# Projection pacing, weight-ring order, sample-phase schedule marks and the last expert fetches of the decoder-step kernel

A Trainium2 kernel in raw Bass, reviewed for correctness before it was run.

## The reference

~~~python
import math
import jax, jax.numpy as jnp
from jax import lax
import numpy as np
D_MODEL = 1024
BATCH = 1
SEQ = 512
DEPTH = 1
DEC_BATCH = 8
DEC_SEQ = 4
PAST_LEN = 1024
PAGE_SIZE = 128
D_CONV = D_MODEL // 2
CONV_W = 31
N_HEADS = 16
HEAD_DIM = D_MODEL // N_HEADS
N_KV_HEADS = 4
KV_GROUP = N_HEADS // N_KV_HEADS
IDX_HEADS = 8
IDX_DIM = 64
TOPK_MAX = 256
Q_BLOCK = 128
ROPE_THETA = 500000.0
ROPE_FRAC = 4
PEER_HEADS = 8
PEER_NKEYS = 128
PEER_N_EXPERTS = PEER_NKEYS * PEER_NKEYS
PEER_DQ = 128
PEER_TOPK = 16
PEER_BLOCK = 128
ALPHA = (2.0 * DEPTH) ** 0.25
BETA = (8.0 * DEPTH) ** -0.25
LN_EPS = 1e-5
kernel_name = 'gated_conformer_dsa_peer_decoder_step'
def _proj_layout():
    sizes = (2 * D_CONV, N_HEADS * HEAD_DIM, N_KV_HEADS * HEAD_DIM, N_KV_HEADS * HEAD_DIM,
             IDX_HEADS * IDX_DIM, IDX_DIM, IDX_HEADS, D_MODEL, D_MODEL)
    pts, acc = [], 0
    for s in sizes[:-1]:
        acc += s
        pts.append(acc)
    return sizes, pts
def layer_norm(x, g, b):
    xf = x.astype(jnp.float32)
    mu = jnp.mean(xf, axis=-1, keepdims=True)
    var = jnp.mean(jnp.square(xf - mu), axis=-1, keepdims=True)
    return ((xf - mu) * lax.rsqrt(var + LN_EPS) * g + b).astype(x.dtype)
def partial_rope(x, pos):
    d = x.shape[-1]
    r = d // ROPE_FRAC
    half = r // 2
    inv = jnp.power(ROPE_THETA, -jnp.arange(half, dtype=jnp.float32) / half)
    ang = pos.astype(jnp.float32)[:, None] * inv
    cos = jnp.cos(ang)[:, None, :]
    sin = jnp.sin(ang)[:, None, :]
    x1 = x[..., :half].astype(jnp.float32)
    x2 = x[..., half:r].astype(jnp.float32)
    rot = jnp.concatenate([x1 * cos - x2 * sin, x2 * cos + x1 * sin], axis=-1)
    return jnp.concatenate([rot.astype(x.dtype), x[..., r:]], axis=-1)
def glu(z):
    a, b = jnp.split(z, 2, axis=-1)
    return a * jax.nn.sigmoid(b)
def project_inputs(x, pos, w_in):
    N, T, _ = x.shape
    _, pts = _proj_layout()
    z = jnp.einsum('ntd,dc->ntc', x, w_in)
    glu_in, q, k, v, qi, ki, wi, g_conv, g_attn = jnp.split(z, pts, axis=-1)
    u = glu(glu_in)
    q = partial_rope(q.reshape(N, T, N_HEADS, HEAD_DIM), pos)
    k = partial_rope(k.reshape(N, T, N_KV_HEADS, HEAD_DIM), pos)
    v = v.reshape(N, T, N_KV_HEADS, HEAD_DIM)
    qi = partial_rope(qi.reshape(N, T, IDX_HEADS, IDX_DIM), pos)
    ki = partial_rope(ki[:, :, None, :], pos)[:, :, 0, :]
    return u, q, k, v, qi, ki, wi, g_conv, g_attn
def conformer_conv(u, prev, conv_w, conv_b, conv_ln_g, conv_ln_b, w_conv_out):
    full = jnp.concatenate([prev, u], axis=1)
    y = lax.conv_general_dilated(full, conv_w[:, None, :], window_strides=(1,), padding='VALID',
                                 dimension_numbers=('NWC', 'WIO', 'NWC'),
                                 feature_group_count=D_CONV) + conv_b
    y = jax.nn.silu(layer_norm(y, conv_ln_g, conv_ln_b))
    out = jnp.einsum('ntc,cd->ntd', y, w_conv_out)
    return out, full[:, -(CONV_W - 1):]
def indexer_scores(qi, wi, ki):
    s = jax.nn.relu(jnp.einsum('nqhd,nld->nqhl', qi, ki).astype(jnp.float32))
    w = wi.astype(jnp.float32) * (IDX_HEADS * IDX_DIM) ** -0.5
    return jnp.einsum('nqh,nqhl->nql', w, s)
def select_keys(score, qpos, topk):
    kpos = jnp.arange(score.shape[-1], dtype=jnp.int32)
    adm = kpos[None, None, :] <= qpos[None, :, None]
    top_s, idx = lax.top_k(jnp.where(adm, score, -jnp.inf), topk)
    return idx, jnp.isfinite(top_s)
def sparse_attend(q, ks, vs, valid):
    N, tq = q.shape[:2]
    qg = q.reshape(N, tq, N_KV_HEADS, KV_GROUP, HEAD_DIM)
    s = jnp.einsum('nqhgd,nqkhd->nqhgk', qg, ks).astype(jnp.float32) * HEAD_DIM ** -0.5
    s = jnp.where(valid[:, :, None, None, :], s, -jnp.inf)
    p = jax.nn.softmax(s, axis=-1)
    o = jnp.einsum('nqhgk,nqkhd->nqhgd', p.astype(vs.dtype), vs)
    return o.reshape(N, tq, N_HEADS * HEAD_DIM)
_gather_rows = jax.vmap(lambda a, i: jnp.take(a, i, axis=0))
def attn_prompt(q, k, v, qi, ki, wi):
    N, T = q.shape[:2]
    topk = min(TOPK_MAX, T // 4)
    nb = T // Q_BLOCK
    pos = jnp.arange(T, dtype=jnp.int32)
    def blocks(a):
        return a.reshape((N, nb, Q_BLOCK) + a.shape[2:]).swapaxes(0, 1)
    def body(xs):
        qb, qib, wib, pb = xs
        idx, valid = select_keys(indexer_scores(qib, wib, ki), pb, topk)
        return sparse_attend(qb, _gather_rows(k, idx), _gather_rows(v, idx), valid)
    o = lax.map(body, (blocks(q), blocks(qi), blocks(wi), pos.reshape(nb, Q_BLOCK)))
    return o.swapaxes(0, 1).reshape(N, T, N_HEADS * HEAD_DIM)
def attn_sample(q, k_new, v_new, qi, ki_new, wi, cache_k, cache_v, cache_kidx, page_table):
    N, tq = q.shape[:2]
    past = page_table.shape[1] * PAGE_SIZE
    L = past + tq
    topk = min(TOPK_MAX, L // 4)
    ki_past = cache_kidx[page_table].reshape(N, past, IDX_DIM)
    ki_all = jnp.concatenate([ki_past, ki_new.astype(ki_past.dtype)], axis=1)
    qpos = past + jnp.arange(tq, dtype=jnp.int32)
    idx, valid = select_keys(indexer_scores(qi, wi, ki_all), qpos, topk)
    in_past = (idx < past)[..., None, None]
    pidx = jnp.minimum(idx, past - 1)
    n_idx = jnp.arange(N, dtype=jnp.int32)[:, None, None]
    phys = page_table[n_idx, pidx // PAGE_SIZE]
    slot = pidx % PAGE_SIZE
    nidx = jnp.clip(idx - past, 0, tq - 1)
    ks = jnp.where(in_past, cache_k[phys, slot], _gather_rows(k_new, nidx))
    vs = jnp.where(in_past, cache_v[phys, slot], _gather_rows(v_new, nidx))
    return sparse_attend(q, ks, vs, valid)
def peer_ffn(x2, peer_w_query, peer_keys1, peer_keys2, peer_u, peer_v):
    n = x2.shape[0]
    qh = jnp.einsum('nd,dhk->nhk', x2, peer_w_query)
    q1, q2 = qh[..., :PEER_DQ // 2], qh[..., PEER_DQ // 2:]
    s1 = jnp.einsum('nhk,hmk->nhm', q1, peer_keys1).astype(jnp.float32)
    s2 = jnp.einsum('nhk,hmk->nhm', q2, peer_keys2).astype(jnp.float32)
    t1, i1 = lax.top_k(s1, PEER_TOPK)
    t2, i2 = lax.top_k(s2, PEER_TOPK)
    cand = (t1[..., :, None] + t2[..., None, :]).reshape(n, PEER_HEADS, PEER_TOPK * PEER_TOPK)
    cidx = (i1[..., :, None] * PEER_NKEYS + i2[..., None, :]).reshape(n, PEER_HEADS, PEER_TOPK * PEER_TOPK)
    ts, j = lax.top_k(cand, PEER_TOPK)
    eidx = jnp.take_along_axis(cidx, j, axis=-1)
    g = jax.nn.softmax(ts, axis=-1)
    u = peer_u[eidx]
    v = peer_v[eidx]
    a = jax.nn.gelu(jnp.einsum('nd,nhed->nhe', x2, u).astype(jnp.float32), approximate=False)
    return jnp.einsum('nhe,nhed->nd', (g * a).astype(v.dtype), v)
def merge_and_channel_mix(x, conv_out, attn_out, g_conv, g_attn, w_out, ln1_g, ln1_b,
                          peer_w_query, peer_keys1, peer_keys2, peer_u, peer_v, ln2_g, ln2_b, blocked):
    m = jax.nn.sigmoid(g_conv) * conv_out + jax.nn.sigmoid(g_attn) * attn_out
    h = layer_norm(ALPHA * x + jnp.einsum('ntd,de->nte', m, w_out), ln1_g, ln1_b)
    N, T, D = h.shape
    h2 = h.reshape(N * T, D)
    fn = lambda hb: peer_ffn(hb, peer_w_query, peer_keys1, peer_keys2, peer_u, peer_v)
    if blocked:
        f = lax.map(fn, h2.reshape(-1, PEER_BLOCK, D)).reshape(N * T, D)
    else:
        f = fn(h2)
    return layer_norm(ALPHA * h + f.reshape(N, T, D), ln2_g, ln2_b)
def setup_inputs(seed: int = 0) -> dict:
    key = jax.random.key(seed)
    ks = jax.random.split(key, 24)
    n_pages = PAST_LEN // PAGE_SIZE
    n_used = DEC_BATCH * n_pages
    n_pool = n_used + max(1, n_used // 4)
    nrm = lambda k, shape: jax.random.normal(k, shape, dtype=jnp.float32)
    sizes, _ = _proj_layout()
    col_scale = jnp.concatenate([jnp.full((s,), sc, dtype=jnp.float32) for s, sc in
                                 zip(sizes, (1.0, 1.0, 1.0, BETA, 1.0, 1.0, 1.0, 1.0, 1.0))])
    page_table = jax.random.permutation(ks[0], n_pool)[:n_used].reshape(DEC_BATCH, n_pages).astype(jnp.int32)
    return {
        'x_prompt': nrm(ks[1], (BATCH, SEQ, D_MODEL)),
        'x_sample': nrm(ks[2], (DEC_BATCH, DEC_SEQ, D_MODEL)),
        'cache_k': nrm(ks[3], (n_pool, PAGE_SIZE, N_KV_HEADS, HEAD_DIM)),
        'cache_v': nrm(ks[4], (n_pool, PAGE_SIZE, N_KV_HEADS, HEAD_DIM)) * BETA,
        'cache_kidx': nrm(ks[5], (n_pool, PAGE_SIZE, IDX_DIM)),
        'state_conv': nrm(ks[6], (DEC_BATCH, CONV_W - 1, D_CONV)) * 0.5,
        'page_table': page_table,
        'w_in': nrm(ks[7], (D_MODEL, sum(sizes))) * D_MODEL ** -0.5 * col_scale,
        'conv_w': nrm(ks[8], (CONV_W, D_CONV)) * CONV_W ** -0.5,
        'conv_b': nrm(ks[9], (D_CONV,)) * 0.01,
        'conv_ln_g': 1.0 + 0.05 * nrm(ks[10], (D_CONV,)),
        'conv_ln_b': 0.01 * nrm(ks[11], (D_CONV,)),
        'w_conv_out': nrm(ks[12], (D_CONV, D_MODEL)) * D_CONV ** -0.5 * BETA,
        'w_out': nrm(ks[13], (D_MODEL, D_MODEL)) * D_MODEL ** -0.5 * BETA,
        'ln1_g': 1.0 + 0.05 * nrm(ks[14], (D_MODEL,)),
        'ln1_b': 0.01 * nrm(ks[15], (D_MODEL,)),
        'peer_w_query': nrm(ks[16], (D_MODEL, PEER_HEADS, PEER_DQ)) * D_MODEL ** -0.5,
        'peer_keys1': nrm(ks[17], (PEER_HEADS, PEER_NKEYS, PEER_DQ // 2)) * (PEER_DQ // 2) ** -0.5,
        'peer_keys2': nrm(ks[18], (PEER_HEADS, PEER_NKEYS, PEER_DQ // 2)) * (PEER_DQ // 2) ** -0.5,
        'peer_u': nrm(ks[19], (PEER_N_EXPERTS, D_MODEL)) * D_MODEL ** -0.5,
        'peer_v': nrm(ks[20], (PEER_N_EXPERTS, D_MODEL)) * BETA,
        'ln2_g': 1.0 + 0.05 * nrm(ks[21], (D_MODEL,)),
        'ln2_b': 0.01 * nrm(ks[22], (D_MODEL,)),
    }
def reference(x_prompt, x_sample, cache_k, cache_v, cache_kidx, state_conv, page_table,
              w_in, conv_w, conv_b, conv_ln_g, conv_ln_b, w_conv_out, w_out, ln1_g, ln1_b,
              peer_w_query, peer_keys1, peer_keys2, peer_u, peer_v, ln2_g, ln2_b):
    yp, ys = x_prompt, x_sample
    for _ in range(DEPTH):
        T = yp.shape[1]
        pos_p = jnp.arange(T, dtype=jnp.int32)
        u, q, k_p, v_p, qi, kidx_p, wi, gc, ga = project_inputs(yp, pos_p, w_in)
        prev0 = jnp.zeros((yp.shape[0], CONV_W - 1, D_CONV), u.dtype)
        conv_o, conv_p = conformer_conv(u, prev0, conv_w, conv_b, conv_ln_g, conv_ln_b, w_conv_out)
        attn_o = attn_prompt(q, k_p, v_p, qi, kidx_p, wi)
        yp = merge_and_channel_mix(yp, conv_o, attn_o, gc, ga, w_out, ln1_g, ln1_b, peer_w_query,
                                   peer_keys1, peer_keys2, peer_u, peer_v, ln2_g, ln2_b, True)
        past = page_table.shape[1] * PAGE_SIZE
        pos_s = past + jnp.arange(ys.shape[1], dtype=jnp.int32)
        u, q, k_s, v_s, qi, kidx_s, wi, gc, ga = project_inputs(ys, pos_s, w_in)
        conv_o, conv_s = conformer_conv(u, state_conv.astype(u.dtype), conv_w, conv_b, conv_ln_g,
                                        conv_ln_b, w_conv_out)
        attn_o = attn_sample(q, k_s, v_s, qi, kidx_s, wi, cache_k, cache_v, cache_kidx, page_table)
        ys = merge_and_channel_mix(ys, conv_o, attn_o, gc, ga, w_out, ln1_g, ln1_b, peer_w_query,
                                   peer_keys1, peer_keys2, peer_u, peer_v, ln2_g, ln2_b, False)
    return (yp, ys, k_p, v_p, kidx_p, conv_p, k_s, v_s, kidx_s, conv_s)
_drawn_inputs = setup_inputs
def setup_inputs(seed=0):
    import zlib
    import numpy as np
    out = dict(_drawn_inputs(seed))
    spreads = {}
    factors = {'conv_b': 4.539, 'conv_ln_b': 6.29, 'ln2_b': 5.67}
    for name, (base, spread) in spreads.items():
        noise = np.random.default_rng([zlib.crc32(name.encode()), seed]).standard_normal(out[name].shape)
        drawn = base * np.exp(spread * noise) if base else spread * noise
        out[name] = __import__('jax').numpy.asarray(drawn.astype(out[name].dtype))
    for name, factor in factors.items():
        out[name] = (out[name] * factor).astype(out[name].dtype)
    return out
~~~

## The kernel before

This version passed the check below.

Parts that the change does not touch are left out, as marked.

~~~python
from contextlib import ExitStack
import numpy as np
import concourse.bass as bass
from concourse import mybir
F32 = mybir.dt.float32
U32 = mybir.dt.uint32
I32 = mybir.dt.int32
ALU = mybir.AluOpType
ACT = mybir.ActivationFunctionType
AX = mybir.AxisListType
P = 128
D_MODEL = 1024
SEQ = 512
N_TILES = SEQ // P
DEC_BATCH, DEC_SEQ = 8, 4
N_SAMPLE = DEC_BATCH * DEC_SEQ
N_TOKENS = SEQ + N_SAMPLE
PAST_LEN, PAGE = 1024, 128
N_PAGES = PAST_LEN // PAGE
N_POOL = 80
D_CONV, CONV_W = 512, 31
N_HEADS, HEAD_DIM, N_KV = 16, 64, 4
KV_GROUP = N_HEADS // N_KV
D_KV = N_KV * HEAD_DIM
IDX_HEADS, IDX_DIM = 8, 64
ROPE_THETA, ROPE_DIM = 500000.0, 16
TOPK_PROMPT = min(256, SEQ // 4)
L_SAMPLE = PAST_LEN + DEC_SEQ
TOPK_SAMPLE = min(256, L_SAMPLE // 4)
PEER_HEADS, PEER_NKEYS, PEER_DQ, PEER_TOPK = 8, 128, 128, 16
SLOTS = PEER_HEADS * PEER_TOPK
ALPHA = 2.0 ** 0.25
LN_EPS = 1e-5
ATT_SCALE = HEAD_DIM ** -0.5
IDX_SCALE = (IDX_HEADS * IDX_DIM) ** -0.5
KC = D_MODEL // P
CC = D_CONV // P
MASKED = -1.0e30
TAKEN = -3.0e38
TAKEN_LIMIT = -2.0e38
Z_A, Z_B = 0, D_CONV
Z_Q = Z_B + D_CONV
Z_K = Z_Q + N_HEADS * HEAD_DIM
Z_QI = Z_K + D_KV
Z_KI = Z_QI + IDX_HEADS * IDX_DIM
Z_V = Z_KI + IDX_DIM
Z_WI = Z_V + D_KV
Z_GC = Z_WI + IDX_HEADS
Z_GA = Z_GC + D_MODEL
Z_COLS = Z_GA + D_MODEL
N_ROT = (Z_V - Z_Q) // HEAD_DIM
HEAD_AT = [(2 * (i // 8) + i % 2) * KV_GROUP + i // 2 % KV_GROUP for i in range(N_HEADS)]
BLK = 512
N_BLK = Z_COLS // BLK
BLK_REST = Z_COLS - N_BLK * BLK
RING = 4
CONV_PARAMS = CONV_W + 3
QB = 2 * DEC_SEQ
# ... lines 59 to 61 left out
def _build(nc, io, ctx):
# ... lines 63 to 77 left out
    def sb(name, cols, parts=P, dt=F32):
        return ctx.enter_context(nc.sbuf_tensor(name, [parts, cols], dt))
# ... lines 80 to 103 left out
    U_COLS = CC * (P + CONV_W - 1)
# ... lines 105 to 122 left out
    bank = [ctx.enter_context(nc.psum_tensor(f"bank{i}", [P, BLK], F32)) for i in range(4)]
    acc = ctx.enter_context(nc.psum_tensor("acc", [P, D_MODEL], F32))
    wide = ctx.enter_context(nc.psum_tensor("wide", [P, D_MODEL], F32))
    s_bank = bank[0:2]
    t_bank = bank[2:4]
    zs = nc.dram_tensor("z_rows", (N_TILES + 1, P, Z_COLS), F32, kind="Internal").ap()
    att_s = nc.dram_tensor("att_sample", (DEC_BATCH, P, HEAD_DIM), F32, kind="Internal").ap()
    e_s = nc.dram_tensor("e_sample", (N_SAMPLE, SLOTS), U32, kind="Internal").ap()
    g_s = nc.dram_tensor("g_sample", (N_SAMPLE, SLOTS), F32, kind="Internal").ap()
    h_s = nc.dram_tensor("h_sample", (N_SAMPLE, D_MODEL), F32, kind="Internal").ap()
# ... lines 133 to 191 left out
    def sem(name):
        return ctx.enter_context(nc.semaphore(name))
# ... lines 194 to 303 left out
    K_COLS = L_SAMPLE
    kv_buf = w_query[:, :].rearrange("p (i n) -> p i n", i=2)
    smp_k = [kv_buf[:, i, 0:2 * PAST_LEN].rearrange("p (j n) -> p j n", j=2) for i in range(2)]
    smp_v = [kv_buf[:, i, 2 * PAST_LEN:].rearrange("p (t n) -> p t n", t=N_PAGES) for i in range(2)]
# ... lines 308 to 326 left out
    smp_choose = queries[0:N_SAMPLE, 2816:3072]
    smp_sel = smp_choose.rearrange("p (b n) -> p b n", b=DEC_BATCH)
    smp_causal = small[0:N_SAMPLE, 168:168 + DEC_SEQ]
    smp_wi = small[0:N_SAMPLE, 160:168]
    smp_stat = small[:, 176:190]
    smp_acc3 = conv_acc[:, 0:CC * N_SAMPLE].rearrange("p (c b n) -> p c b n", c=CC, b=DEC_BATCH)
    smp_acc = conv_acc[:, 0:CC * N_SAMPLE].rearrange("p (c n) -> p c n", c=CC)
    page_s = small[0:1, 192:192 + DEC_BATCH * N_PAGES].bitcast(I32)
    def wait_apart(eng, semaphore, value):
        eng.wait_ge(semaphore, value)
        eng.sem_inc(passed, 1)
    S_T = N_TILES
    block = ctx.enter_context(nc.Block())
    GROUPS = 9
    LAG = 6
    N_STEPS = SLOTS + LAG
    N_GROUPS_B = 2 * (N_BLK + 1)
    Q_SLOTS = SLOTS // 4
    PROJ_EARLY = PROJ_TAIL = 0.48
    AT_IDX, AT_TOPK, AT_ATT, AT_TAIL, AT_PEER = 0.05, 0.09, 0.20, 0.48, 0.71
    HEAD_STEP = (AT_TAIL - AT_ATT) / N_HEADS
    AT_S_SUM, AT_S_TOPK, AT_S_ATT, AT_S_TAIL, AT_S_END = 0.05, 0.27, 0.58, 1.14, 1.7
    S_IDX_STEP = (AT_S_TOPK - AT_S_SUM) / DEC_BATCH
    S_ATT_STEP = (AT_S_TAIL - AT_S_ATT) / (DEC_BATCH + 0.2)
    LAST = N_TILES - 1
    def is_tile(v, *tiles):
        return isinstance(v, int) and v in tiles
    DVE_FROM = int(AT_S_ATT * N_STEPS) - LAG
    V_SLOTS = {LAST - 1: SLOTS, LAST: SLOTS, S_T: Q_SLOTS}
    dve_slots = {LAST - 1: [s for s in range(DVE_FROM, SLOTS) if s % 2], LAST: list(range(1, SLOTS, 2)), S_T: []}
    pe_slots = {v: [s for s in range(n) if s not in dve_slots[v]] for v, n in V_SLOTS.items()}
    def on_pe(v, s):
        return not is_tile(v, *V_SLOTS) or s in pe_slots[v]
    def number(v, s):
        return (pe_slots[v] if on_pe(v, s) else dve_slots[v]).index(s) if is_tile(v, *V_SLOTS) else s
    def summed_before(v):
        if is_tile(v, LAST, S_T):
            return (LAST - 1) * SLOTS + sum(len(pe_slots[k]) for k in range(LAST - 1, v))
        return v * SLOTS
    def added_before(v):
        return sum(len(dve_slots[k]) for k in range(LAST - 1, v))
    PER_TILE = 16 * SLOTS // RING
    def home(v, s):
        if not is_tile(v, LAST, S_T):
            return v_ring, s % RING, v_in, v * PER_TILE + (s // RING * 16 + 16)
        place = s // 2 % RING
        landed = s // 2 // RING * 16 + 16 + (PER_TILE // 2 if v == S_T else 0)
        if s % 2:
            return u_ring, place, u_in, N_TILES * PER_TILE + landed + (Q_SLOTS * 16 // RING if v == S_T else 0)
        return v_ring, place, v_in, LAST * PER_TILE + landed
    def conv_at(x, n):
        return x if n == P else AT_S_TOPK + 0.04 + (x - AT_TAIL) * 2.5
    def tail_at(x, n):
        return x if n == P else AT_S_TAIL + (x - 0.54) * (AT_S_END - AT_S_TAIL) / (1.0 - 0.54)
    def group_at(g, last=1.0, lead=0):
        x = max(g - lead, 0) / (N_GROUPS_B - lead)
        marks = ((0, 0), (PROJ_EARLY, AT_TAIL), (PROJ_TAIL, AT_PEER), (2, AT_PEER + (last - AT_PEER) * (2 - PROJ_TAIL) / (1 - PROJ_TAIL)))
        for (x0, at0), (x1, at1) in zip(marks, marks[1:]):
            if x < x1:
                return at0 + (at1 - at0) * (x - x0) / (x1 - x0) + 0.001 * min(g, lead)
    half_at = {}
    for k in range(2, 2 * N_BLK + 2):
        half_at[max(int(group_at(k - 1, 0.95) * N_STEPS) + 2, max(half_at, default=0) + 1)] = k
    class Strand:
        def __init__(self, pieces):
            self.pieces = pieces
            self.at = next(pieces, None)
        def step(self):
            self.at = next(self.pieces, None)
    def weave(front, slots, upto=None):
        while slots.at is not None or (front.at is not None and (upto is None or front.at < upto)):
            if slots.at is None or (front.at is not None and front.at < slots.at and (upto is None or front.at < upto)):
                front.step()
            else:
                slots.step()
    def nothing():
        return Strand(iter(()))
    @block.sync
    def _(sp):
        sp.dma_start(page_s[:, :], io["page_table"]).then_inc(table_in, 16)
        sp.dma_start(xT_a, io["xT_a"]).then_inc(xT_in, 16)
        for r in range(2):
            sp.dma_start(w_ring[:, r], io["w_in"][r]).then_inc(w_in[r], 16)
        with sp.Fori(1, N_BLK // 2) as i:
            for r in range(2):
                sp.wait_ge(projected, i * 2 + (r - 1))
                sp.dma_start(w_ring[:, r], io["w_in"][i * 2 + r]).then_inc(w_in[r], 16)
        sp.dma_start(xT_b, io["xT_b"]).then_inc(xT_b_in, 16)
        sp.wait_ge(projected, N_BLK - 1)
        sp.dma_start(w_ring[:, 0, :, 0:BLK_REST], io["w_in_rest"]).then_inc(w_in[0], 16)
        for k in range(2):
            sp.wait_ge(z_stored[k], 16 * (N_BLK // 2 + 1) + 16 * (k < 1))
        def tile_loads(t, n):
            sp.wait_ge(routed, t + 1)
            sp.dma_start(zt[0:n, :], zs[t, 0:n, :]).then_inc(z_loaded, 16)
            sp.dma_start(rope[0:n, :], io["rope"][t, 0:n, :]).then_inc(z_loaded, 16)
        def norm_loads(t, n, x_rows):
            sp.wait_ge(hu_ready, t + 1)
            sp.dma_start(h_t[0:n, :], x_rows).then_inc(x_in, 16)
            sp.dma_start(ln_gb[0:n], io["ln1"].partition_broadcast(n)).then_inc(x_in, 16)
        def front(t):
            tile_loads(t, P)
            sp.dma_start(causal[:, :], io["causal"][t]).then_inc(z_loaded, 16)
            sp.wait_ge(u_ready, t + 1)
            sp.dma_start(io["conv_prompt"], zt[P - (CONV_W - 1):P, Z_A:Z_A + D_CONV]).then_inc(rows_out, 16)
            sp.wait_ge(roped, t + 1)
            sp.dma_start(io["k_prompt"][t], zt[:, Z_K:Z_K + D_KV]).then_inc(rows_out, 16)
            sp.dma_start(io["v_prompt"][t], zt[:, Z_V:Z_V + D_KV]).then_inc(rows_out, 16)
            sp.dma_start(io["kidx_prompt"][t], zt[:, Z_KI:Z_KI + IDX_DIM]).then_inc(rows_out, 16)
# ... lines 436 to 444 left out
        def page(b, j):
            at = b * N_PAGES + j
            return sp.value_load(page_s[0:1, at:at + 1], min_val=0, max_val=N_POOL - 1)
        def index_pages(b):
            pages = [page(b, j) for j in range(N_PAGES)]
# ... lines 450 to 454 left out
        def front_sample():
# ... lines 456 to 478 left out
            for b in range(2, DEC_BATCH):
                yield AT_S_SUM + (b - 1) * S_IDX_STEP
                index_pages(b)
            yield AT_S_TOPK + 0.01
            sp.wait_ge(rows_out, 64 * N_TILES + 80)
            sp.wait_ge(t_copied, N_TILES * GROUPS + 5)
            sp.dma_start(smp_vnew, zs[S_T, 0:n, Z_V:Z_V + D_KV].rearrange("(b q) n -> q b n", q=DEC_SEQ)).then_inc(vnew_in, 16)
            for b in range(DEC_BATCH):
                if b >= 2:
                    yield AT_S_ATT + (b - 1.2) * S_ATT_STEP
                pages = [page(b, j) for j in range(N_PAGES)]
                if b >= 2:
# ... lines 491 to 494 left out
                if b >= 2:
                    yield AT_S_ATT + (b - 1.0) * S_ATT_STEP
                    sp.wait_ge(s_pv, b)
                for j in range(N_PAGES):
# ... lines 499 to 506 left out
            sp.wait_ge(s_pv, DEC_BATCH + 1)
            sp.dma_start(w_query[:, :], io["w_query"]).then_inc(w_query_in, 16)
            sp.wait_ge(s_o, DEC_BATCH + 1)
            sp.dma_start(att_s[DEC_BATCH - 1], smp_o).then_inc(s_rows, 16)
            sp.wait_ge(s_rows, 16 * DEC_BATCH + 16)
            for b in range(DEC_BATCH):
                rows = att_s[b].rearrange("(h q) d -> q h d", q=QB)[0:DEC_SEQ]
                dst = zt[b * DEC_SEQ:(b + 1) * DEC_SEQ, Z_Q:Z_Q + D_MODEL].rearrange("q (h d) -> q h d", h=N_HEADS)
                sp.dma_start(dst, rows).then_inc(scratch_in, 16)
            norm_loads(S_T, n, io["x_rows"][S_T, 0:n, :])
        front(0)
        sp.wait_ge(projected_b, N_GROUPS_B)
        for j in range(2):
            sp.dma_start(xT_c[j], io[f"xT_c{j}"]).then_inc(xT_c_in, 16)
        sp.wait_ge(z_stored_b, 16 * N_GROUPS_B)
        front(1)
        sp.wait_ge(z_stored_c, 16 * N_GROUPS_B)
        with sp.Fori(1, N_TILES - 1) as t:
            front(t + 1)
            finish(t - 1, P, summed_before(t) + RING, io["y_prompt"][t - 1])
        sample = Strand(front_sample())
        weave(sample, nothing(), 1.0)
        finish(N_TILES - 2, P, summed_before(N_TILES - 1) + RING, io["y_prompt"][N_TILES - 2])
        weave(sample, nothing())
        n = N_SAMPLE
        sp.wait_ge(routed, S_T + 2)
# ... lines 533 to 538 left out
        for k in range(4):
            rows, cols = slice(n * k, n * (k + 1)), slice(Q_SLOTS * k, Q_SLOTS * (k + 1))
            sp.dma_start(e_u[rows, 0:Q_SLOTS], e_s[:, cols]).then_inc(scratch_in, 16)
            sp.dma_start(g_u[rows, 0:Q_SLOTS], g_s[:, cols]).then_inc(scratch_in, 16)
            sp.dma_start(h_u[rows, :], h_s).then_inc(scratch_in, 16)
        finish(N_TILES - 1, P, summed_before(S_T) + RING, io["y_prompt"][N_TILES - 1])
        finish(S_T, n, summed_before(S_T) + Q_SLOTS + RING, io["y_sample"])
        sp.wait_ge(y_stored, 16 * (N_TILES + 2))
        sp.wait_ge(rows_out, 64 * N_TILES + 80)
    @block.gpsimd
    def _(pool):
        for dst in (uT, kT, kiT, vrows):
            nc.gpsimd.memset(dst, 0.0).then_inc(s_zero, 1)
        nc.gpsimd.memset(zero, 0.0).then_inc(s_zero, 1)
        for s_ in (eu_ready, gu_ready):
            pool.sem_inc(s_, 1)
        for dst, src in ((ident, "ident"), (conv_p, "conv_params")):
            pool.dma_start(dst[:, :], io[src]).then_inc(consts_in, 16)
        pool.dma_start(iota16, io["iota16"]).then_inc(consts_in, 16)
        pool.dma_start(quarter, io["quarter"]).then_inc(consts_in, 16)
        pool.wait_ge(s_zero, 5)
        def keep_values(t):
            pool.wait_ge(z_loaded, 48 * t + 48)
            nc.gpsimd.tensor_copy(v3[:, t, :], zt[:, Z_V:Z_V + D_KV]).then_inc(v_kept, 1)
        def hand_over(u, v):
            if v is not None:
                pool.wait_ge(dotted, v * SLOTS + SLOTS + RING)
                wait_apart(pool, summed, summed_before(v) + RING)
                if is_tile(v, LAST):
# ... lines 568 to 570 left out
            if u is not None:
# ... lines 572 to 576 left out
                wait_apart(pool, eu_ready, u + 2)
        def fetch(ring, place, table, numbers, s, done):
            offs = bass.IndirectOffsetOnAxis(ap=numbers[:, s:s + 1], axis=0)
            nc.gpsimd.indirect_dma_start(ring[:, place, :], None, table, offs).then_inc(done[place], 16)
        def fetch_u(u, s):
            if s == 0 and is_tile(u, S_T):
                pool.wait_ge(added, added_before(S_T) + 1)
            wait_apart(pool, dotted, u * SLOTS + s + 1)
            fetch(u_ring, s % RING, io["peer_u"], e_u, s, u_in)
        def fetch_v(v, s):
            ring, place, done, _ = home(v, s)
            if s == 0:
                wait_apart(pool, y_stored, v * 16 + 16)
            else:
                back = s - (2 * RING if is_tile(v, LAST, S_T) else RING)
                if back >= 0 and on_pe(v, back):
                    wait_apart(pool, summed, summed_before(v) + (number(v, back) + 1 + RING))
                elif back >= 0:
                    pool.wait_ge(added, added_before(v) + number(v, back) + 2)
            fetch(ring, place, io["peer_v"], e_v, s, done)
        pool.wait_ge(projected, N_BLK)
        later_weights = {2: (w_conv_out, "w_conv_out"), 4: (w_out, "w_out"), 5: (w_query, "w_query"),
                         6: (peer_keys, "peer_keys")}
        for i in range(N_BLK + 1):
            if i >= 2:
                pool.wait_ge(projected_b, 2 * (i - 1))
            elif i == 1:
                pool.wait_ge(projected, N_BLK + 1)
            place = (i + 1) % 2
            dst, src = (w_ring[:, place], io["w_in"][i]) if i < N_BLK else (w_ring[:, place, :, 0:BLK_REST],
                                                                            io["w_in_rest"])
            pool.dma_start(dst, src).then_inc(w_in_b[i % 2], 16)
            if i == 1:
                keep_values(0)
            if i in later_weights:
                dst, src = later_weights[i]
                pool.dma_start(dst[:, :], io[src]).then_inc(weights_in, 16)
        pool.wait_ge(projected_b, N_GROUPS_B)
        def fetch_half(k):
            i, half = k // 2, k % 2
            if i >= 1:
                if half == 0:
                    pool.wait_ge(half_used, i)
                else:
                    pool.wait_ge(projected_c, 2 * i)
            rows = slice(KC // 2 * half, KC // 2 * (half + 1))
            if i < N_BLK:
                pool.dma_start(w_halves[:, half], io["w_in"][i][:, rows, :]).then_inc(w_in_c[half], 16)
            else:
                pool.dma_start(w_halves[:, half, :, 0:BLK_REST], io["w_in_rest"][:, rows, :]).then_inc(w_in_c[half], 16)
        fetch_half(0)
        fetch_half(1)
        hand_over(0, None)
        for s in range(SLOTS):
            if s in half_at:
                fetch_half(half_at[s])
            fetch_u(0, s)
            if s == 6:
                keep_values(1)
        with pool.Fori(1, N_TILES - 1) as t:
            hand_over(t, t - 1)
            for s in range(N_STEPS):
                if s < SLOTS:
                    fetch_u(t, s)
                if s >= LAG:
                    fetch_v(t - 1, s - LAG)
                if s == 6:
                    keep_values(t + 1)
        hand_over(N_TILES - 1, N_TILES - 2)
        for s in range(N_STEPS):
            if s < SLOTS:
                fetch_u(N_TILES - 1, s)
            if s >= LAG:
                fetch_v(N_TILES - 2, s - LAG)
            if s == 2:
                pool.wait_ge(routed, S_T + 1)
                nc.gpsimd.memset(smp_qall, 0.0).then_inc(s_zero, 1)
                nc.gpsimd.memset(smp_qbd, 0.0).then_inc(s_zero, 1)
        hand_over(None, N_TILES - 1)
        for s in range(SLOTS):
            fetch_v(N_TILES - 1, s)
        pool.wait_ge(scratch_in, 16 * 20)
        for s in range(Q_SLOTS):
            fetch_u(S_T, s)
        pool.wait_ge(dotted, S_T * SLOTS + Q_SLOTS + RING)
        pool.wait_ge(summed, summed_before(S_T) + RING)
        nc.gpsimd.tensor_copy(e_v, e_u).then_inc(ev_ready, 1)
        pool.wait_ge(ev_ready, S_T + 1)
        for s in range(Q_SLOTS):
            fetch_v(S_T, s)
    @block.scalar
    def _(act):
        chain = Chain(act, act_chain)
        act.sem_inc(z_copied, 2)
        for k in range(2):
            act.sem_inc(z_stored[k], 16)
        act.sem_inc(y_stored, 16)
        act.sem_inc(hu_ready, 1)
        def store_block(i, r, width):
            act.wait_ge(projected, i * 2 + (r + 1))
            act.wait_ge(z_stored[r], i * 16 + 16)
            nc.scalar.copy(z_stage[:, r, 0:width], bank[r][:, 0:width]).then_inc(z_copied, 1)
            act.wait_ge(z_copied, i * 2 + (r + 3))
            act.dma_start(zs[0, :, bass.ds(i * (2 * BLK) + r * BLK, width)],
                          z_stage[:, r, 0:width]).then_inc(z_stored[r], 16)
        with act.Fori(0, N_BLK // 2) as i:
            store_block(i, 0, BLK)
            store_block(i, 1, BLK)
        store_block(N_BLK // 2, 0, BLK_REST)
        def store_blocks(first, at, ready, copied, stored):
            for g in range(N_GROUPS_B):
                yield at(g)
                i, t = g // 2, first + g % 2
                n = P if t < S_T else N_SAMPLE
                width = BLK if i < N_BLK else BLK_REST
                act.wait_ge(ready, g + 1)
                if g:
# ... lines 694 to 697 left out
        def gates(t, n):
            act.wait_ge(z_loaded, 48 * t + 48)
            nc.scalar.activation(zt[0:n, Z_B:Z_B + D_CONV], zt[0:n, Z_B:Z_B + D_CONV], ACT.Sigmoid).then_inc(sig_b, 1)
            nc.scalar.activation(zt[0:n, Z_GC:], zt[0:n, Z_GC:], ACT.Sigmoid).then_inc(gates_ready, 1)
        def copy_group(g, dst, src):
            act.wait_ge(transposed, g + 1)
            nc.scalar.copy(dst, src).then_inc(t_copied, 1)
        def deviation(number, n):
            act.wait_ge(var_ready, number + 1)
# ... lines 707 to 717 left out
        def tail(t, n):
            quarters = lambda x: x[:, :].rearrange("p (c n) -> p c n", c=4)[:, :, 0:n]
            for r in range(2):
                yield tail_at(0.552 + 0.003 * r, n)
# ... lines 722 to 744 left out
            nc.scalar.activation(gate[0:n, :], logits[0:n, :], ACT.Exp).then_inc(exp_ready, 1)
        def front(t):
            yield 0.0
            gates(t, P)
# ... lines 749 to 785 left out
        def front_sample():
# ... lines 787 to 811 left out
            for b in range(DEC_BATCH):
                new = slice(b * DEC_SEQ, (b + 1) * DEC_SEQ)
                yield AT_S_SUM + b * S_IDX_STEP
                if b >= 2:
                    act.wait_ge(s_idx_mm, b - 1)
                nc.scalar.copy(smp_qi[b % 2], qi_all[:, :, new]).then_inc(s_new, 1)
                yield AT_S_SUM + (b + 0.3) * S_IDX_STEP
                act.wait_ge(s_idx_mm, b + 1)
                act.wait_ge(s_idx_sum, b + 2)
# ... lines 821 to 825 left out
            def queries_of(b):
# ... lines 827 to 832 left out
                nc.scalar.copy(smp_eb, smp_e[:, b, :]).then_inc(s_qbd, 1)
            yield AT_S_ATT - 0.02
            queries_of(0)
            for b in range(DEC_BATCH):
                at = AT_S_ATT + b * S_ATT_STEP
                yield at + 0.2 * S_ATT_STEP
                act.wait_ge(s_max, b + 1)
                pieces = ((s_bank[0][:, :], 0), (s_bank[1][:, :], BLK), (t_bank[0][:, 0:DEC_SEQ], 2 * BLK))
                for j, (src, col) in enumerate(pieces):
                    last = nc.scalar.activation(smp_p[:, col:col + src.shape[1]], src, ACT.Exp, bias=smp_stat[:, 4:5],
                                                scale=ATT_SCALE, accum_out=smp_stat[:, 5 + j:6 + j])
                last.then_inc(s_exp, 1)
                if b + 1 < DEC_BATCH:
                    queries_of(b + 1)
                for j, (src, lo, hi) in enumerate(((t_bank[1], 0, 4), (wide[:, 0:BLK], 4, 8))):
                    yield at + (0.42 + 0.05 * j) * S_ATT_STEP
                    act.wait_ge(s_pt, b * 3 + j + 1)
                    if j == 0:
                        act.wait_ge(s_pv, b + 1)
                    nc.scalar.copy(smp_pt[:, lo:hi, :], src[:, :].rearrange("p (t n) -> p t n", t=4)).then_inc(s_ptc, 1)
                act.wait_ge(s_pt, b * 3 + 3)
                nc.scalar.copy(smp_pt[0:DEC_SEQ, 8, :], wide[0:DEC_SEQ, BLK:BLK + P]).then_inc(s_ptc, 1)
            yield from tail(S_T, n)
        def hand_over(u, v, n=SLOTS, total=None):
            if v is not None:
                act.wait_ge(dotted, v * SLOTS + SLOTS + RING if total is None else total)
                nc.scalar.activation(gelu_a[:, 0:n], dots[:, 0:n], ACT.Gelu).then_inc(gelued, 1)
            if u is not None:
                act.wait_ge(routed, u + 2)
                if v is not None:
                    act.wait_ge(hu_read, v + 1)
                nc.scalar.copy(h_u, h_t).then_inc(hu_ready, 1)
            if v is not None:
                act.wait_ge(weighted, v + 1)
        def diagonals(v, n, lag, m, weights_id):
            for s in range(n):
                if not on_pe(v, s):
                    continue
                yield (s + lag - 1) / N_STEPS
                act.wait_ge(summed, summed_before(v) + (number(v, s) + 1))
                nc.scalar.activation(dg[:, number(v, s) % RING, 0:m], weights_id, ACT.Copy,
                                     scale=w_v[:, s:s + 1]).then_inc(diag_ready, 1)
        def finish(v, n):
            act.wait_ge(var2_ready, v + 1)
            nc.scalar.activation(f_rstd[0:n, :], f_mean_var[0:n, 1:2], ACT.Sqrt).then_inc(std2_ready, 1)
        act.wait_ge(consts_in, 64)
        act.wait_ge(s_zero, 5)
        weave(Strand(front(0)), Strand(store_blocks(1, lambda g: group_at(g + 1.4, lead=2), projected_b, z_copied_b, z_stored_b)))
        hand_over(0, None)
        act.wait_ge(z_stored_b, 16 * N_GROUPS_B)
        weave(Strand(front(1)), Strand(store_blocks(3, lambda g: group_at(g + 1.6 - 0.5 * (g % 2), 0.95),
                                                     projected_c, z_copied_c, z_stored_c)))
        with act.Fori(1, N_TILES - 1) as t:
            hand_over(t, t - 1)
            weave(Strand(front(t + 1)), Strand(diagonals(t - 1, SLOTS, LAG, P, ident[:, :])))
            finish(t - 1, P)
        hand_over(N_TILES - 1, N_TILES - 2)
        sample = Strand(front_sample())
        weave(sample, Strand(diagonals(N_TILES - 2, SLOTS, LAG, P, ident[:, :])), 1.0)
        finish(N_TILES - 2, P)
        hand_over(None, N_TILES - 1)
        weave(sample, Strand(1 + x for x in diagonals(N_TILES - 1, SLOTS, 0, P, ident[:, :])))
        finish(N_TILES - 1, P)
        hand_over(None, S_T, Q_SLOTS, S_T * SLOTS + Q_SLOTS + RING)
        weave(nothing(), Strand(diagonals(S_T, Q_SLOTS, 0, N_SAMPLE, quarter)))
        finish(S_T, N_SAMPLE)
    @block.tensor
    def _(pe):
        def project(i, r, width):
            pe.wait_ge(z_copied, i * 2 + (r + 1))
            for c in range(KC):
                last = nc.tensor.matmul(bank[r][:, 0:width], xT_a[:, c, :], w_ring[:, r, c, 0:width], start=(c == 0),
                                        stop=(c == KC - 1))
            last.then_inc(projected, 1)
        pe.wait_ge(xT_in, 16)
        with pe.Fori(0, N_BLK // 2) as i:
            for r in range(2):
                pe.wait_ge(w_in[r], i * 16 + 16)
                project(i, r, BLK)
        pe.wait_ge(w_in[0], 16 * (N_BLK // 2) + 16)
        project(N_BLK // 2, 0, BLK_REST)
        def project_b():
            pe.wait_ge(xT_b_in, 16)
            for g in range(N_GROUPS_B):
                i, t = g // 2, g % 2
                width = BLK if i < N_BLK else BLK_REST
                yield group_at(g, lead=2)
                pe.wait_ge(w_in_b[i % 2], 16 * (i // 2) + 16)
                if g >= 2:
                    pe.wait_ge(z_copied_b, g - 1)
                for c in range(KC):
                    if c == KC // 2:
                        yield group_at(g + 0.5, lead=2)
                    last = nc.tensor.matmul(acc[:, g % 2 * BLK:g % 2 * BLK + width], xT_b[:, c, t * P:(t + 1) * P],
                                            w_ring[:, (i + 1) % 2, c, 0:width], start=(c == 0), stop=(c == KC - 1))
                last.then_inc(projected_b, 1)
        def project_c():
            for k in range(2 * (N_BLK + 1)):
                i, half = k // 2, k % 2
                width = BLK if i < N_BLK else BLK_REST
                yield group_at(k, 0.95)
                if k == 0:
                    pe.wait_ge(xT_c_in, 32)
                    pe.wait_ge(z_copied_b, N_GROUPS_B)
                pe.wait_ge(w_in_c[half], 16 * i + 16)
                for j, n in enumerate((P, N_SAMPLE)):
                    if j:
                        yield group_at(k + 0.5, 0.95)
                    if half == 0 and i:
                        pe.wait_ge(z_copied_c, 2 * (i - 1) + j + 1)
                    for c in range(KC // 2):
                        last = nc.tensor.matmul(acc[0:n, j * BLK:j * BLK + width], xT_c[j][:, KC // 2 * half + c, :],
                                                w_halves[:, half, c, 0:width], start=(half == 0 and c == 0),
                                                stop=(half == 1 and c == KC // 2 - 1))
                    if half == 1:
                        last.then_inc(projected_c, 1)
                if half == 0:
                    last.then_inc(half_used, 1)
        def transpose_group(dst, parts, n, width):
            for i, part in enumerate(parts):
                last = nc.tensor.transpose(dst[0:width, i * n:(i + 1) * n], part, ident[0:n, 0:n])
            last.then_inc(transposed, 1)
        def product(dst, n, lhs, rhs, chunks, done, lo, hi):
            for half in range(2):
                for c in range(chunks):
                    yield lo + (hi - lo) * (half * chunks + c) / (2 * chunks)
                    last = nc.tensor.matmul(dst[0:n, half * BLK:(half + 1) * BLK], lhs[:, c, 0:n],
                                            rhs[:, c, half * BLK:(half + 1) * BLK], start=(c == 0),
                                            stop=(c == chunks - 1))
            last.then_inc(done, 1)
        def halves(src, n, done):
            for r in range(2):
                for c in range(4):
                    last = nc.tensor.transpose(t_bank[r][:, c * P:c * P + n], src[0:n, (4 * r + c) * P:(4 * r + c + 1) * P],
                                               ident[0:n, 0:n])
                last.then_inc(done, 1)
        def conv(t, n):
# ... lines 970 to 985 left out
            else:
                pe.wait_ge(s_summed_out, 1)
            if isinstance(t, int) and t == 0:
                pe.wait_ge(weights_in, 64)
            yield from product(wide, n, cy3, wco, CC, conv_mm, conv_at(0.51, n), conv_at(0.537, n))
        def tail(t, n):
# ... lines 992 to 995 left out
            pe.wait_ge(m_copied, 2 * t + 2)
            yield from product(wide, n, aT3, wou, KC, out_mm, tail_at(0.56, n), tail_at(0.618, n))
            yield tail_at(0.638, n)
            pe.wait_ge(h_ready, t + 1)
# ... lines 1000 to 1004 left out
            for r in range(2):
                for h in range(4):
                    yield tail_at(0.65 + 0.006 * (4 * r + h), n)
                    for c in range(KC):
                        col = (4 * r + h) * PEER_DQ
                        last = nc.tensor.matmul(s_bank[r][:, h * P:h * P + n], wqu[:, c, col:col + PEER_DQ],
# ... lines 1011 to 1014 left out
            for j in range(4):
# ... lines 1016 to 1020 left out
                last.then_inc(key_mm, 1)
        def front(t):
            here = t * GROUPS
            heads = lambda col, k: [zt[:, col + HEAD_DIM * (4 * k + i):col + HEAD_DIM * (4 * k + i + 1)] for i in range(4)]
# ... lines 1025 to 1161 left out
        def experts(v, n, lag, m):
            for s in range(n):
# ... lines 1164 to 1167 left out
                if s == 0:
                    pe.wait_ge(acc_taken, v + 1)
                    for half in range(2):
                        nc.tensor.matmul(acc[0:m, half * BLK:(half + 1) * BLK], zero[:, 0:m], wou[:, half, 0:BLK],
                                         start=True, stop=False, skip_group_check=True)
                pe.wait_ge(landed[place], value)
                pe.wait_ge(diag_ready, summed_before(v) + (number(v, s) + 1))
                for half in range(2):
# ... lines 1176 to 1191 left out
    def _(dve):
        chain = Chain(dve, dve_chain)
        V = nc.vector
# ... lines 1195 to 1210 left out
        def take_top(values, rounds, lo, hi):
            top = top8[0:values.shape[0], :]
            for k in range(rounds):
# ... lines 1214 to 1217 left out
                chain.link(V.match_replace(values, top, values, TAKEN))
        def norm(dst, src, n, width, number, second=False):
            st, mv, rs = (f_stats, f_mean_var, f_rstd) if second else (stats, mean_var, rstd)
            k = width // BLK
# ... lines 1222 to 1239 left out
        def tail(t, n):
# ... lines 1241 to 1310 left out
            V.tensor_tensor(g3, g3, g_inv[0:n, :].unsqueeze(2).to_broadcast([n, PEER_HEADS, PEER_TOPK]),
                            ALU.mult).then_inc(routed, 1)
        def front(t):
            yield 0.0
            rotate(t, P)
# ... lines 1316 to 1438 left out
        def products(u, n):
            for s in range(n):
# ... lines 1441 to 1444 left out
                V.tensor_tensor_reduce(out=u_ring[:, s % RING, :], in0=u_ring[:, s % RING, :], in1=h_u, scale=1.0,
                                       scalar=0.0, op0=ALU.mult, op1=ALU.add,
                                       accum_out=dots[:, s:s + 1]).then_inc(dotted, 1)
        def sums(v, lag):
            dve.wait_ge(hu_read, v + 1)
            dve.wait_ge(weighted, v + 1)
            for s in range(SLOTS):
# ... lines 1452 to 1454 left out
                yield (s + lag) / N_STEPS
                dve.wait_ge(landed[place], value)
                dve.wait_ge(added, added_before(v) + number(v, s) + 1)
                V.scalar_tensor_tensor(y_v, ring[:, place, :], w_v[:, s:s + 1], y_v, ALU.mult,
# ... lines 1459 to 1484 left out
        weave(Strand(front(1)), Strand(products(0, SLOTS)))
        dve.wait_ge(projected_c, N_GROUPS_B)
        chain.restart()
        with dve.Fori(1, N_TILES - 1) as t:
# ... lines 1489 to 1515 left out
def kernel(**inputs):
# ... lines 1517 to 1550 left out
    arrays = {
# ... lines 1552 to 1571 left out
        "iota16": np.tile(np.arange(PEER_TOPK, dtype=f), (P, 1)),
        "quarter": np.tile(np.eye(N_SAMPLE, dtype=f), (4, 1)),
# ... lines 1574 to 1597 left out
    for name, array in arrays.items():
        io[name] = nc.dram_tensor(name, array.shape, mybir.dt.from_np(array.dtype), kind="ExternalInput").ap()
    for name, shape in outputs.items():
        io[name] = nc.dram_tensor(name, shape, F32, kind="ExternalOutput").ap()
# ... lines 1602 to 1616 left out
~~~

## The change

The change simplifies how the later tiles' input projection is paced against the front work: a two-slope `group_at` without a lead, 60 % of the groups before the tail, and half-block fetch steps derived from it directly. The weight ring for tiles 1 and 2 starts in place 0 once the first projection is complete, and the remaining weights load one or two steps sooner in that loop. The sample tile's attention and tail marks move earlier, which hands a few more of the second-last tile's expert slots to the vector engine. At the end, the sample's value-row fetches wait for each freed `u_ring` place rather than for all dot products.

~~~diff
--- before.py
+++ after.py
@@ -341,12 +341,12 @@
     LAG = 6
     N_STEPS = SLOTS + LAG
     N_GROUPS_B = 2 * (N_BLK + 1)
     Q_SLOTS = SLOTS // 4
-    PROJ_EARLY = PROJ_TAIL = 0.48
+    PROJ_EARLY = 0.6
     AT_IDX, AT_TOPK, AT_ATT, AT_TAIL, AT_PEER = 0.05, 0.09, 0.20, 0.48, 0.71
     HEAD_STEP = (AT_TAIL - AT_ATT) / N_HEADS
-    AT_S_SUM, AT_S_TOPK, AT_S_ATT, AT_S_TAIL, AT_S_END = 0.05, 0.27, 0.58, 1.14, 1.7
+    AT_S_SUM, AT_S_TOPK, AT_S_ATT, AT_S_TAIL, AT_S_END = 0.05, 0.24, 0.52, 1.10, 1.5
     S_IDX_STEP = (AT_S_TOPK - AT_S_SUM) / DEC_BATCH
     S_ATT_STEP = (AT_S_TAIL - AT_S_ATT) / (DEC_BATCH + 0.2)
     LAST = N_TILES - 1
     def is_tile(v, *tiles):
@@ -377,17 +377,13 @@
     def conv_at(x, n):
         return x if n == P else AT_S_TOPK + 0.04 + (x - AT_TAIL) * 2.5
     def tail_at(x, n):
         return x if n == P else AT_S_TAIL + (x - 0.54) * (AT_S_END - AT_S_TAIL) / (1.0 - 0.54)
-    def group_at(g, last=1.0, lead=0):
-        x = max(g - lead, 0) / (N_GROUPS_B - lead)
-        marks = ((0, 0), (PROJ_EARLY, AT_TAIL), (PROJ_TAIL, AT_PEER), (2, AT_PEER + (last - AT_PEER) * (2 - PROJ_TAIL) / (1 - PROJ_TAIL)))
-        for (x0, at0), (x1, at1) in zip(marks, marks[1:]):
-            if x < x1:
-                return at0 + (at1 - at0) * (x - x0) / (x1 - x0) + 0.001 * min(g, lead)
-    half_at = {}
-    for k in range(2, 2 * N_BLK + 2):
-        half_at[max(int(group_at(k - 1, 0.95) * N_STEPS) + 2, max(half_at, default=0) + 1)] = k
+    def group_at(g, last=1.0):
+        x = g / N_GROUPS_B
+        return x / PROJ_EARLY * AT_TAIL if x < PROJ_EARLY else \
+            AT_PEER + (x - PROJ_EARLY) / (1 - PROJ_EARLY) * (last - AT_PEER)
+    half_at = {int(group_at(k - 1, 0.95) * N_STEPS) + 2: k for k in range(2, 2 * N_BLK + 2)}
     class Strand:
         def __init__(self, pieces):
             self.pieces = pieces
             self.at = next(pieces, None)
@@ -410,11 +406,11 @@
         with sp.Fori(1, N_BLK // 2) as i:
             for r in range(2):
                 sp.wait_ge(projected, i * 2 + (r - 1))
                 sp.dma_start(w_ring[:, r], io["w_in"][i * 2 + r]).then_inc(w_in[r], 16)
-        sp.dma_start(xT_b, io["xT_b"]).then_inc(xT_b_in, 16)
         sp.wait_ge(projected, N_BLK - 1)
         sp.dma_start(w_ring[:, 0, :, 0:BLK_REST], io["w_in_rest"]).then_inc(w_in[0], 16)
+        sp.dma_start(xT_b, io["xT_b"]).then_inc(xT_b_in, 16)
         for k in range(2):
             sp.wait_ge(z_stored[k], 16 * (N_BLK // 2 + 1) + 16 * (k < 1))
         def tile_loads(t, n):
             sp.wait_ge(routed, t + 1)
@@ -593,22 +589,18 @@
                     wait_apart(pool, summed, summed_before(v) + (number(v, back) + 1 + RING))
                 elif back >= 0:
                     pool.wait_ge(added, added_before(v) + number(v, back) + 2)
             fetch(ring, place, io["peer_v"], e_v, s, done)
-        pool.wait_ge(projected, N_BLK)
-        later_weights = {2: (w_conv_out, "w_conv_out"), 4: (w_out, "w_out"), 5: (w_query, "w_query"),
-                         6: (peer_keys, "peer_keys")}
+        keep_values(0)
+        pool.wait_ge(projected, N_BLK + 1)
+        later_weights = {1: (w_conv_out, "w_conv_out"), 2: (w_out, "w_out"), 4: (w_query, "w_query"),
+                         5: (peer_keys, "peer_keys")}
         for i in range(N_BLK + 1):
             if i >= 2:
                 pool.wait_ge(projected_b, 2 * (i - 1))
-            elif i == 1:
-                pool.wait_ge(projected, N_BLK + 1)
-            place = (i + 1) % 2
-            dst, src = (w_ring[:, place], io["w_in"][i]) if i < N_BLK else (w_ring[:, place, :, 0:BLK_REST],
+            dst, src = (w_ring[:, i % 2], io["w_in"][i]) if i < N_BLK else (w_ring[:, i % 2, :, 0:BLK_REST],
                                                                             io["w_in_rest"])
             pool.dma_start(dst, src).then_inc(w_in_b[i % 2], 16)
-            if i == 1:
-                keep_values(0)
             if i in later_weights:
                 dst, src = later_weights[i]
                 pool.dma_start(dst[:, :], io[src]).then_inc(weights_in, 16)
         pool.wait_ge(projected_b, N_GROUPS_B)
@@ -657,13 +649,14 @@
             fetch_v(N_TILES - 1, s)
         pool.wait_ge(scratch_in, 16 * 20)
         for s in range(Q_SLOTS):
             fetch_u(S_T, s)
-        pool.wait_ge(dotted, S_T * SLOTS + Q_SLOTS + RING)
         pool.wait_ge(summed, summed_before(S_T) + RING)
         nc.gpsimd.tensor_copy(e_v, e_u).then_inc(ev_ready, 1)
         pool.wait_ge(ev_ready, S_T + 1)
         for s in range(Q_SLOTS):
+            if s % 2 and s < 2 * RING:
+                pool.wait_ge(dotted, S_T * SLOTS + Q_SLOTS - RING + s // 2 + 1 + RING)
             fetch_v(S_T, s)
     @block.scalar
     def _(act):
         chain = Chain(act, act_chain)
@@ -876,9 +869,9 @@
             act.wait_ge(var2_ready, v + 1)
             nc.scalar.activation(f_rstd[0:n, :], f_mean_var[0:n, 1:2], ACT.Sqrt).then_inc(std2_ready, 1)
         act.wait_ge(consts_in, 64)
         act.wait_ge(s_zero, 5)
-        weave(Strand(front(0)), Strand(store_blocks(1, lambda g: group_at(g + 1.4, lead=2), projected_b, z_copied_b, z_stored_b)))
+        weave(Strand(front(0)), Strand(store_blocks(1, lambda g: group_at(g + 1.4), projected_b, z_copied_b, z_stored_b)))
         hand_over(0, None)
         act.wait_ge(z_stored_b, 16 * N_GROUPS_B)
         weave(Strand(front(1)), Strand(store_blocks(3, lambda g: group_at(g + 1.6 - 0.5 * (g % 2), 0.95),
                                                      projected_c, z_copied_c, z_stored_c)))
@@ -915,17 +908,17 @@
             pe.wait_ge(xT_b_in, 16)
             for g in range(N_GROUPS_B):
                 i, t = g // 2, g % 2
                 width = BLK if i < N_BLK else BLK_REST
-                yield group_at(g, lead=2)
+                yield group_at(g)
                 pe.wait_ge(w_in_b[i % 2], 16 * (i // 2) + 16)
                 if g >= 2:
                     pe.wait_ge(z_copied_b, g - 1)
                 for c in range(KC):
                     if c == KC // 2:
-                        yield group_at(g + 0.5, lead=2)
+                        yield group_at(g + 0.5)
                     last = nc.tensor.matmul(acc[:, g % 2 * BLK:g % 2 * BLK + width], xT_b[:, c, t * P:(t + 1) * P],
-                                            w_ring[:, (i + 1) % 2, c, 0:width], start=(c == 0), stop=(c == KC - 1))
+                                            w_ring[:, i % 2, c, 0:width], start=(c == 0), stop=(c == KC - 1))
                 last.then_inc(projected_b, 1)
         def project_c():
             for k in range(2 * (N_BLK + 1)):
                 i, half = k // 2, k % 2
~~~

## The check

The check is the build for the chip, then a run in the instruction-level simulator with its race detector on. The run must end, and the outputs must be finite and agree with the reference within bounds. The ways it can end:

A. it passes
B. a data race: two accesses to the same memory (SBUF, PSUM or DRAM) that nothing orders, a PSUM bank conflict among them
C. a semaphore race: a wait that different increments can meet, or an increment or clear that is not ordered with a wait and can change what the wait sees
D. deadlock or hang: instructions wait on each other for ever, whether the build finds the cycle, the simulator stops, or the run times out
E. NaN or inf turns up in an output or on the way
F. wrong values: finite, but they differ from the reference by more than the check allows
G. a read of memory that was never written or still holds another tile's data, or an access out of bounds
H. the build refuses the kernel: no space, an operand or instruction that the hardware rules do not allow, or a check of the builder such as low-precision accumulation
I. the chip stops the program with an error

## The review, before the run

Constants used: `Z_COLS` = 5192, `N_BLK` = 10, `BLK_REST` = 72, `N_GROUPS_B` = 22, `SLOTS` = 128, `N_STEPS` = 134.

**half_at without de-duplication.** A key collision, or a key of 128 or more, would drop a half block and hang PE.
- For g = 1..13 the key is int(4.873·g)+2, giving 6, 11, … 65.
- For g = 14..20 the slope is 3.65, giving 100 … 121.
- All 20 keys are distinct and below 128. With `fetch_half(0)` and `fetch_half(1)` that makes 22 halves.

**Order of fetch_half.**
- Half k is requested two steps after `group_at(k-1)`. It needs PE's half k−2, which ends at `group_at(k-1.5)`, so the producer comes first, also across the 0.48→0.71 gap.
- For k = 15, Pool is at step 100 and PE at 96.2.
- k = 2 now falls at step 6, before `keep_values(1)`. It only needs project_c's first half, at position 0.018.

**Projection b.**
- PE group g waits for `z_copied_b` of g−2. ACT's copy sits at `group_at(g-0.6)`, before PE's `group_at(g)`.
- Group 13 now straddles the gap with its accumulation open in `acc`. Later loops run `experts` into `acc` alongside the same `front`, so `front` does not use `acc`.

**w_ring.**
- The up-front `projected, N_BLK + 1` wait covers both places: block 9 in place 1 and the remainder in place 0.
- Later loads wait for `2 * (i - 1)`, which is block i−2 fully used. Loader and PE both use `i % 2`, as does `w_in_b`.

**keep_values(0) first.**
- It needs `z_loaded` 48, which follows SP's `z_stored` waits (112 and 96, every tile-0 store). Nothing on that path needs a later Pool instruction.
- The old code also had it before i = 2, so every late weight still loads after tile 0 is stored.
- PE waits `weights_in, 64` at 0.51. Pool's fourth load needs `projected_b` 8, reached near 0.27.

**xT_b** is loaded later, and PE still waits on `xT_b_in`.

**Last fetches.** u_ring is the sharp edge.
- Odd s < 8 waits for `dotted` 545 + s//2. With the four initial credits, that is 29 + s//2 sample products done.
- Place s//2 was last used by product 28 + s//2, so the wait is exact. Odd s ≥ 9 waits on `summed` for s−8.
- Even slots use `v_ring`, guarded by `summed_before(S_T) + RING` and `y_stored`.
- Copying `e_u` to `e_v` earlier is safe. The sample fetches only read `e_u`. The old readers of `e_v` are covered by `summed` and by the `added` wait in `fetch_u(S_T, 0)`.
- `u_in` counts 2048 + 256 + 128 still match `home`.

**Slot split.**
- `DVE_FROM` goes from 71 to 63, so 33 DVE slots and 95 PE slots. All waits derive these through `number`, `summed_before` and `added_before`.
- `dg` restarts at place 0 for the next tile, but ACT's `finish` waits `var2_ready` first, so 95 not dividing by 4 does no harm.
- The first DVE sum is at 0.5149, just before 0.52. It was 0.5746 before 0.58, so the relation is the same.

**Sample marks.** This place deserves the least trust.
- The cut at 1.0 moves from attention batch 6.15 to 6.79, so batch 6's exponentials and transpose copies now precede `finish(N_TILES - 2)`. A consumer before the cut whose producer is after it would hang.
- The visible positions are consistent. ACT uses b+0.2, b+0.42 and b+0.47. SP's batch-7 loads are at 5.8 and 6.0 and need product 5.
- The tail starts at 1.10, after the cut. Some PE and DVE positions are hidden, but each strand keeps its code order.

**Layouts, dtypes and numerics.** Nothing changes but the split of fp32 sums.

A 86 %, B 4 %, C 2 %, D 5 %, E 0.5 %, F 1 %, G 1 %, H 0.5 %, I 0 %.
Forecast: A

## The result

The version passed the check.

## Which parts matter

Each of these was run through the same check:

- the change without its part at lines 597 to 610 (from `pool.wait_ge(projected, N_BLK)`) of the kernel before: failed with a data race ("RaceCondition: Single-core race (core 0) / READ(rings) without proper synchronization with prior op WRITE(rings) that updates w_in_b1 to 16, but this READ only waited on w_in_b1 >= 0. The prior op is SDMA packets on SWDGE queue 0 (qPoolDynamic) engines 0,1,2,3,4,5,6,7,8,9,10,11,12,13,14,15 (#5 on engine 0). / Prior Instruction I-2167 :  PL DMACopy wait:S[projected]>=11 out=[dt.float32@rings_set:[[8192, 128], [1, 4096]]] in=[dt.float32@w_in_set+524288:[[4096, 128], [1, 4096]]] queue=qPoolDynamic mode=Copy oob_is_err=True cce_op=AluOpType.bypass single_pac")

## Why

Much of the change moves positions in the weave, but what makes it safe is semaphores.

**Places of `w_ring`.** The new loader writes block i to `w_ring[:, i % 2]` and signals `w_in_b[i % 2]`. PE reads `w_ring[:, i % 2, c, 0:width]` after waiting for that same semaphore. The run without the Pool part at lines 597 to 610 decides this place. There the old loader still used `place = (i + 1) % 2`, while PE already read `i % 2`. Block 1 (`w_in_set+524288`) went to the start of `rings` and signalled `w_in_b1`, but PE's group 0 reads place 0 after waiting only for `w_in_b[0]`. The tool says so: the read "only waited on w_in_b1 >= 0". Loader and reader must therefore change together.

**Start of the loader.** `pool.wait_ge(projected, N_BLK + 1)` means that both places of the first projection have been read, the remainder in place 0 included. `keep_values(0)` before it waits for `z_loaded` 48, which SP issues only after both `z_stored` waits, so the wait on 11 is already met by then. Later loads wait for `projected_b, 2 * (i - 1)`, when both groups of block i−2 are finished. A wait for one group fewer would let the load overwrite the block while tile 2's group still reads it (not run).

**Late weights.** Four loads give the 64 that PE expects in `weights_in`. The last has key 5 and needs `projected_b` 8, whose group 7 ends near position 0.27. Groups up to 12 lie before the gap, but how late a key could be depends on where PE's wait is emitted, which the printed lines do not show. With key 10 the load would wait for 18 groups. PE's wait for the weights stands before group 17 in PE's order, so each would wait for the other (not run).

**`half_at`.** With no guard against equal keys, the spacing must do the work. Group numbers 1 to 13 give keys 6 to 65, from positions 4.87 steps apart. Numbers 14 to 20 give 100 to 121, from positions 3.65 steps apart. These 20 distinct keys below 128, and the two fetches before the loop, make 22 halves. A spacing below one step could drop a half, and PE would wait for ever on `w_in_c` (not run).

**Last fetches.** For odd s below 8, place s//2 of `u_ring` was last used by sample product 28 + s//2. With four credits and 512 earlier products, its end brings `dotted` to 545 + s//2. The new wait is 512 + 32 − 4 + s//2 + 1 + 4, the same number. One less would let the fetch land on a row still being multiplied (not run). From s = 9 the place is guarded by `summed` of slot s−8. Even slots use `v_ring`, behind the wait on `y_stored` 80.

**The copy `e_u` to `e_v`.** It no longer waits for all dot products. The sample's fetches only read `e_u`. The old readers of `e_v` have landed by the waits on `summed` and on `added`.

**Slot split and marks.** `DVE_FROM` falls from 71 to 63. Slot numbers and thresholds come from the same lists through `number`, `summed_before` and `added_before`. The cut at 1.0 now falls after batch 6's exponentials.

The pass covers all this together. It does not show which of the margins above are tight, and it tests no mark alone. Several PE and DVE positions are left out.

## On a chip

The pass leaves open whether the new pacing is faster, since no timing is shown. The Trainium skill's SBUF page says that a DMA issued from GpSimd waits for its descriptors while the Vector engine runs in a 2-port mode. The fetches here are issued from GpSimd, so their spacing on a chip may differ, though the semaphores still order them.

## The review in hindsight

The forecast was right. The step nearest to the evidence was "Loader and PE both use `i % 2`, as does `w_in_b`": breaking exactly that agreement produced the race in the run with the Pool part left out. The exact count at the end, 545 + s//2 against product 28 + s//2, closed the other sharp place.

One step is loose. The review says that PE waits for `weights_in` "at 0.51". That wait stands before the `yield from product(...)` whose first yield is 0.51, and a strand runs its code up to the next yield. The wait is therefore emitted at the position of the yield before it, which lies in lines left out. The bound needed in PE's order is that this position comes after group 7's end near 0.27, and the pass shows no hang there.

## What to carry to other kernels

When a ring's start place is changed, check the loader's place, the reader's place and the semaphore index together; in the left-out run the reader's place and the semaphore index agreed, the loader's place did not, and the result was a data race. The kernel before used `(i + 1) % 2` for both places with `i % 2` for the semaphore and passed, so the indices need not be the same expression, but PE's wait must prove that the load into the place it reads is complete, as a wait on the semaphore that this load signals does. When one long wait is replaced by a wait per place, compute which use of that place was the last and turn it into the semaphore's value, initial credits included. When a guard against equal keys is removed from a schedule table, list the keys, check that the loop reaches each of them, and compare their number, plus the fetches outside the table, with the number of pieces the consumer waits for.
